# A change to a kernel

A Trainium2 kernel in Tile for eight cores. Each change is traced through the code before it is run; then its result is given, and at the end why.

## The inputs

From the reference program:

~~~python
D_MODEL = 2048
BATCH = 1
SEQ = 256
DEPTH = 1
GRID_W = 64
CTX_LEN = 256
MIX_WIDTH = D_MODEL
RWKV_WIDTH = D_MODEL // 2
RWKV_HEAD = 64
RWKV_HEADS = RWKV_WIDTH // RWKV_HEAD
W_LORA = 64
A_LORA = 64
G_LORA = 128
GMLP_WIDTH = MIX_WIDTH - RWKV_WIDTH
GMLP_GROUPS = 16
GMLP_GROUP = GMLP_WIDTH // GMLP_GROUPS
CHUNK = 128
D_FF = 5632
N_MOD = 9
RWKV_IN = 3 * RWKV_WIDTH + W_LORA + A_LORA + G_LORA
IN_WIDTH = RWKV_IN + 2 * GMLP_WIDTH
RWKV_SPLITS = (RWKV_WIDTH, 2 * RWKV_WIDTH, 3 * RWKV_WIDTH,
               3 * RWKV_WIDTH + W_LORA, 3 * RWKV_WIDTH + W_LORA + A_LORA)
ALPHA = (2.0 * DEPTH) ** 0.25
BETA = (8.0 * DEPTH) ** -0.25
LN_EPS = 1e-5
GN_EPS = 64e-5
kernel_name = "hymba_rwkv7_gmlp_macaron_deepnorm_dit"
_first_inputs = setup_float32
_narrow_inputs = setup_float32
~~~

The reference program's inputs, by name, type and shape, before any split over the cores:

~~~text
x: bfloat16 [1, 256, 2048]
c: bfloat16 [1, 2048]
ctx: bfloat16 [1, 256, 2048]
c_ctx: bfloat16 [2048]
w_ada: bfloat16 [1, 2048, 18432]
b_ada: bfloat16 [1, 18432]
ln_g: bfloat16 [1, 3, 2048]
ln_b: bfloat16 [1, 3, 2048]
ffn_a_wi: bfloat16 [1, 2048, 11264]
ffn_a_wo: bfloat16 [1, 5632, 2048]
ffn_b_wi: bfloat16 [1, 2048, 11264]
ffn_b_wo: bfloat16 [1, 5632, 2048]
w_in: bfloat16 [1, 2048, 5376]
mu_shift: bfloat16 [1, 3328]
w0: bfloat16 [1, 2, 1024]
w_up: bfloat16 [1, 2, 64, 1024]
a0: bfloat16 [1, 2, 1024]
a_up: bfloat16 [1, 2, 64, 1024]
g_up: bfloat16 [1, 128, 1024]
k_k: bfloat16 [1, 1024]
k_a: bfloat16 [1, 1024]
r_k: bfloat16 [1, 16, 64]
gn_g: bfloat16 [1, 1024]
gn_b: bfloat16 [1, 1024]
gm_ln_g: bfloat16 [1, 1024]
gm_ln_b: bfloat16 [1, 1024]
gm_ws: bfloat16 [1, 16, 128, 128]
gm_bs: bfloat16 [1, 16, 128]
w_out: bfloat16 [1, 2048, 2048]
~~~

## The kernel

This version passes the check below. Parts that the changes do not touch are left out, as marked.

~~~python
import ml_dtypes
import numpy as np
import concourse.bass as bass
from concourse import mybir
OP = mybir.AluOpType
AF = mybir.ActivationFunctionType
BF = mybir.dt.bfloat16
F32 = mybir.dt.float32
RG = [list(range(8))]
ALPHA = 2.0 ** 0.25
LN_EPS = 1e-5
GN_EPS = 64e-5
LOGW = -0.5 * float(np.exp(-0.5))
GELU_C = 0.7978845608028654
D = 2048
FF = 704
T = 256
def input_shard_spec():
    return {}
def _consts():
    p = np.arange(128)
    ident = np.eye(128)
    block = (p[:, None] // 64 == p[None, :] // 64) * 1.0
# ... lines 24 to 30 left out
    for s in range(6):
        same = (a[:, None] >> (s + 1)) == (j[None, :] >> (s + 1))
        up_p = ((a[:, None] >> s) & 1) == 1
        up_j = ((j[None, :] >> s) & 1) == 1
        lv.append((same & up_p & ~up_j, same & ~up_p & up_j))
    for low, upp in lv:
        masks.append(np.concatenate([low, upp], 1) * 1.0)
    masks.append(np.concatenate([lv[0][1], lv[0][0]], 1) * 1.0)
    cls = [(p % 4 == q) for q in range(4)] + [(p % 2 == 0), (p % 2 == 1)]
    cls = np.stack(cls, 1) * 1.0
# ... lines 41 to 43 left out
    arr = np.concatenate([ident, block, eq, cls, np.zeros((128, 2)), sel, ident - block / 64], 1)
    return arr.astype(ml_dtypes.bfloat16), np.concatenate(masks, 1).astype(ml_dtypes.bfloat16)
def kernel(tc, ins, outs):
    nc = tc.nc
    V, S, G, PE = nc.vector, nc.scalar, nc.gpsimd, nc.tensor
    psp = nc.sync.partition_id()
# ... lines 50 to 56 stand in the diff
                kw["tag"] = tag
            if bufs:
                kw["bufs"] = bufs
            return pool.tile(shape, dt, name=name, **kw)
        cnt = [0]
        def ps(tag, bufs, shape=(128, 512), dt=F32):
            cnt[0] += 1
            return pp.tile(list(shape), dt, name=f"ps{cnt[0]}", tag=tag, bufs=bufs)
        def pf():
            return ps("ffn", 2)
        def pd():
            return ps("dn", 2)
        def p1(dt=F32, n=512):
            return ps("s1", 4, (128, n), dt)
        def mm(out, lhsT, rhs, start, stop):
            PE.matmul(out, lhsT, rhs, start=start, stop=stop, skip_group_check=True)
        def tt(eng, out, a, b, op):
            eng.tensor_tensor(out, a, b, op=op)
# ... lines 75 to 80 left out
                cc.wait_inc(recv, inc, acquire=[out])
                return cc.last_trigger
        def xchg2(outs_, in_, compute, **kw):
# ... lines 84 to 93 stand in the diff
            i = nc.sync.dma_start(out=out, in_=in_)
            if len(recent) >= depth[0]:
                after(i, recent[-depth[0]])
            recent.append(i)
# ... lines 98 to 103 left out
        S.dma_start(out=cst[:], in_=cdram[:, :])
        ident = cst[:, 0:128]
        block = cst[:, 128:256]
        i64 = cst[:, 256:320]
        cls = cst[:, 320:326]
# ... lines 109 to 111 left out
        S.dma_start(out=cT[:, 0, :], in_=ins["c"][0].rearrange("(p k) -> p k", k=16))
        S.dma_start(out=cT[:, 1, :], in_=ins["c_ctx"].rearrange("(p k) -> p k", k=16))
        wada_v = ins["w_ada"][0].rearrange("(p k) n -> p k n", k=16)
        wada = {}
        def load_wada(j):
            ts_ = []
            for kh in range(2):
# ... lines 119 to 137 left out
        def load_wi(nm, grps):
            wi = ins[f"ffn_{nm}_wi"][0].rearrange("(k p) n -> p k n", p=128)
            w = {}
            for grp in grps:
                for kh in range(2):
                    ks = slice(kh * 8, kh * 8 + 8)
                    if grp < 2:
                        for q, off in (("g", 0), ("u", 5632)):
                            w[q, grp, kh] = st(f"w{q}{nm}{grp}{kh}", [128, 8, 256], tag=f"w{q}{grp}{kh}")
                            ld(w[q, grp, kh][:], wi[:, ks, bass.ds(psp * FF + off + grp * 256, 256)])
                    else:
                        t = st(f"wt{nm}{kh}", [128, 8, 384], tag=f"wt{kh}")
                        ld(t[:, :, 0:192], wi[:, ks, bass.ds(psp * FF + 512, 192)])
                        ld(t[:, :, 192:256], wi[:, ks, bass.ds(psp * FF + 5632 + 640, 64)])
                        ld(t[:, :, 256:384], wi[:, ks, bass.ds(psp * FF + 5632 + 512, 128)])
                        w["t", kh] = t
            return w
        def load_wo(nm):
            wo = ins[f"ffn_{nm}_wo"][0]
            o = []
            for kt in range(6):
                t = st(f"wo{nm}{kt}", [128, D], tag=f"wo{kt}")
                n = 128 if kt < 5 else 64
                if n == 64:
                    G.memset(t[64:128, :], 0.0)
                ld(t[0:n, :], wo[bass.ds(psp * FF + kt * 128, n), :])
                o.append(t)
            return o
        wA = load_wi("a", (0,))
# ... lines 167 to 213 left out
        def col(r):
            return prT[:, r:r + 1]
        def lng(l):
            return prT[:, 64 + l * 16:64 + l * 16 + 16]
        def lnb(l):
            return prT[:, 112 + l * 16:112 + l * 16 + 16]
# ... lines 220 to 234 left out
        for r, nm in ((39, "k_k"), (40, "k_a"), (42, "gn_g"), (43, "gn_b"), (18, "gm_ln_g"), (19, "gm_ln_b")):
# ... lines 236 to 238 left out
        for n, nm in enumerate(("ln_g", "ln_b")):
            S.dma_start(out=lnp[n * 48:n * 48 + 48, :], in_=ins[nm][0].rearrange("l (k p) -> (l k) p", p=128))
        modF = st("modF", [128, 9, 2, 16], F32)
        def do_mods(js, behind=None):
            n = len(js)
            own = st(f"mo{js[0]}", [128, n, 2, 2], F32)
            for jj, j in enumerate(js):
                pm = p1()
                for i in range(2):
                    for k in range(16):
                        mm(pm[:, i * 2:i * 2 + 2], wada[j][k // 8][:, k % 8, i * 128:i * 128 + 128], csb[:, :, k], k == 0, k == 15)
                bj = bT[:].rearrange("p (i j) -> p i j", j=9)[:, :, j:j + 1]
                i_ = V.tensor_tensor(own[:, jj], pm[:, 0:4].rearrange("p (i s) -> p i s", s=2), bj.broadcast_to([128, 2, 2]), op=OP.add)
                if behind is not None:
                    after(i_, behind)
                if j % 3 == 1:
                    V.tensor_scalar_add(own[:, jj], own[:, jj], 1.0)
            al = st(f"ma{js[0]}", [128, 8, n, 2, 2], F32)
            xchg(al[:], own[:], stream="mods", repeat="R p j i s -> S p R j i s")
            for jj, j in enumerate(js):
                for i in range(2):
                    V.tensor_copy(modF[:, j].rearrange("p s (r i) -> p s r i", i=2)[:, :, :, i],
                                  al[:, :, jj, i, :].rearrange("p r s -> p s r"))
        xT = {}
        xres = {}
        def do_transposes(s):
            xT[s] = st(f"xT_{s}", [128, 16, T], tag=f"h_{s}")
            for k in range(0, 16, 2):
                pt = ps("s1", 4, (128, 2, T), BF)
                for kk in range(2):
                    for b in range(2):
                        PE.transpose(pt[:, kk, b * 128:b * 128 + 128], xin[s][:, b, (k + kk) * 128:(k + kk + 1) * 128], ident)
                if k % 4 == 0:
                    V.tensor_copy(xT[s][:, k:k + 2, :], pt[:])
                else:
                    S.copy(xT[s][:, k:k + 2, :], pt[:])
            xres[s] = st(f"xres_{s}", [128, 16, 32])
            V.tensor_copy(xres[s][:], xT[s][:, :, bass.ds(pdve * 32, 32)])
        def modulate0(s):
            si = 0 if s == "x" else 1
            for k in range(16):
                V.tensor_scalar(xT[s][:, k, :], xT[s][:, k, :], modF[:, 1, si, k:k + 1],
                                modF[:, 0, si, k:k + 1], op0=OP.mult, op1=OP.add)
            return lambda k: xT[s][:, k, :].rearrange("p (r t) -> p r t", t=32)
        def silu_mul(nm, f, pq, n):
            a = st(f"act_{nm}{f}", [128, T], tag=f"act{f}")
            th = st(f"th_{nm}{f}", [128, T], F32, tag="th", bufs=2)
            up = pq[:, 256:512] if n == 128 else pq[64:128, 0:256]
            if n < 128:
                G.memset(a[n:128, :], 0.0)
            S.activation(th[0:n], pq[0:n, 0:256], AF.Tanh, scale=0.5)
            V.scalar_tensor_tensor(th[0:n], th[0:n], 1.0, pq[0:n, 0:256], op0=OP.add, op1=OP.mult)
            tt(V, a[0:n], th[0:n], up, OP.mult)
# ... lines 292 to 298 stand in the diff
                    for half, q in enumerate("gu"):
# ... lines 300 to 319 stand in the diff
                    for q in range(2):
                        dt_ = half * 8 + d2 * 2 + q
                        n = len(acts)
                        for kt in range(n):
                            mm(pq[:, q * 256:q * 256 + 256], o[kt][:, dt_ * 128:dt_ * 128 + 128], acts[kt][:], kt == 0, kt == n - 1)
                    for q in range(2):
                        dt_ = half * 8 + d2 * 2 + q
                        dst = part[:, half, :, d2 * 2 + q, :]
                        src = r3(pq[:, q * 256:q * 256 + 256])
                        if q == 0:
# ... lines 330 to 337 stand in the diff
            last_gate[0] = V.tensor_scalar_mul(gt[:], modF[:, 3 * m + 2, si, :], f / ALPHA)
            return gt
        def bt_(ap, n=16):
# ... lines 341 to 347 stand in the diff
            for half in range(2):
                hs = slice(half * 8, half * 8 + 8)
                pq = p1()
                for r in range(8):
                    mm(pq[:, 0:256], ident, got[half][:, r].rearrange("p d t -> p (d t)"), r == 0, r == 7)
# ... lines 353 to 360 stand in the diff
            tt(V, sm[:, 1], sm[:, 1], sm[:, 2], OP.subtract)
            S.activation(sm[:, 2], sm[:, 1], AF.Ln, bias=epsc[:, 0:1])
            S.activation(sm[:, 3], sm[:, 2], AF.Exp, scale=-0.5)
# ... lines 364 to 392 stand in the diff
        depth[0] = 3
        wA.update(load_wi("a", (1,)))
        load_x("ctx")
        wA.update(load_wi("a", (2,)))
        load_wada(2)
# ... lines 398 to 412 stand in the diff
        ld(mks[:].rearrange("p m d j -> p (m d j)"), mdram[:, :])
        def mask(i, n):
            return mks[:, i].unsqueeze(2).broadcast_to([128, 2, n, 64])
        wup = st("wup", [128, 2, 128])
        aup = st("aup", [128, 2, 128])
        gup = st("gup", [128, 128])
        G.memset(wup[:], 0.0)
        G.memset(aup[:], 0.0)
        ld(wup[0:64], ins["w_up"][0].rearrange("d l n -> l d n")[:, :, bass.ds(psp * 128, 128)])
        ld(aup[64:128], ins["a_up"][0].rearrange("d l n -> l d n")[:, :, bass.ds(psp * 128, 128)])
        ld(gup[:], ins["g_up"][0][:, bass.ds(psp * 128, 128)])
        for nm in ("wag", "k", "v", "r", "u", "v2"):
            load_win(nm)
        depth[0] = 1
        for j in (5, 6, 7, 8):
            load_wada(j)
        wsn = st("wsn", [128, 2, 128])
        ld(wsn[:], ins["gm_ws"][0].rearrange("g p q -> p g q")[:, bass.ds(psp * 2, 2), :])
        bs2 = st("bs2", [2, 128])
# ... lines 432 to 459 stand in the diff
            off = 128 if nm == "g" else 0
            for k in range(16):
                mm(r3(pq[:, 0:256]), w[:, k, off:off + 128], h(k), k == 0, k == 15)
            key = (nm, s)
            if s == "x":
                pad = st(f"pad_{nm}{s}", [128, 6, 66], tag="pad", bufs=2)
                G.memset(pad[:], 0.0)
                S.copy(pad[:, 1:5, 1:65], pq[:, 0:256].rearrange("p (r c) -> p r c", c=64))
                dg = diags[nm, s]
                views = [pad[:, 1:5, 1:65], pad[:, 1:5, 0:64], pad[:, 1:5, 2:66], pad[:, 0:4, 1:65], pad[:, 2:6, 1:65]]
            else:
                pad = st(f"pad_{nm}{s}", [128, 258], tag="pad", bufs=2)
                G.memset(pad[:], 0.0)
                S.copy(pad[:, 1:257], pq[:, 0:256])
                dg = diags[nm, s]
                views = [pad[:, 1:257], pad[:, 0:256], pad[:, 2:258]]
            o = pd()
            for n, v in enumerate(views):
                dst = o[:, 0:256].rearrange("p (r c) -> p r c", c=64) if s == "x" else o[:, 0:256]
                mm(dst, dg[:, n, :], v, n == 0, n == len(views) - 1)
            return o[:, 0:256]
        def bc2(ap):
            return ap.unsqueeze(1).broadcast_to([128, 2, T])
        def fl(t):
            return t.rearrange("p d t -> p (d t)")
        def prep(h, s, R):
            isx = s == "x"
            wk = lambda nm, shape, dt=F32: st(f"{nm}_{s}", shape, dt, tag=f"m_{nm}")
            keep = lambda nm, shape, dt=BF: st(f"{nm}_{s}", shape, dt, tag=f"k_{nm}_{s if nm in ('GT', 'H', 'eL') else ''}")
            wa = project(h, "wa", s)
            twa = wk("twa", [128, T], BF)
            S.activation(twa[0:64], wa[0:64], AF.Tanh)
            V.tensor_copy(twa[64:128], wa[64:128])
            k_ps = project(h, "k", s)
            xk = wk("xk", [128, T], BF)
            S.copy(xk[:], k_ps)
            kk = wk("kk", [128, T])
            V.tensor_scalar_mul(kk[:], k_ps, col(39))
# ... lines 498 to 518 stand in the diff
                mm(zw[:, d * 256:d * 256 + 256], wup[:, d, :], twa[:], True, True)
                mm(za[:, d * 256:d * 256 + 256], aup[:, d, :], twa[:], True, True)
            lw = wk("lw", [128, 2, T])
            ic = wk("ic", [128, 2, T])
# ... lines 523 to 528 stand in the diff
            mm(ss[:, 0:256], block, sq[:], True, True)
            nr = wk("nr", [128, T])
            V.tensor_scalar_max(nr[:], ss[:, 0:256], 1e-24)
# ... lines 532 to 537 stand in the diff
            R["eL"] = eL
            S.activation(eL[:], cf[:].rearrange("p d (c l) -> p d c l", l=64)[:, :, :, 63], AF.Exp)
            ex = wk("ex", [128, 2, T])
            tt(V, ex[:, 0, :], cf[:, 0, :], lw[:, 0, :], OP.subtract)
# ... lines 542 to 584 stand in the diff
            Ktt = keep("Ktt", [128, 2, 2, 128])
            pt = ps("s1", 4, (128, 4, 128), BF)
            for d in range(2):
                for b in range(2):
                    PE.transpose(pt[:, d * 2 + b, :], Ap[:, d, b * 128:b * 128 + 128], ident)
            for hh in range(2):
                V.tensor_copy(RHS[:, :, hh, :, 64:128], pt[:, :, hh * 64:hh * 64 + 64].rearrange("p (d b) k -> p d b k", d=2))
            pt = ps("s1", 4, (128, 8, 128), BF)
            for d in range(2):
                for b in range(2):
                    PE.transpose(pt[:, d * 2 + b, :], Bn[:, d, b * 128:b * 128 + 128], ident)
                    PE.transpose(pt[:, 4 + d * 2 + b, :], Kt[:, d, b * 128:b * 128 + 128], ident)
            S.copy(Bt[:].rearrange("p d b k -> p (d b) k"), pt[:, 0:4, :])
            S.copy(Ktt[:].rearrange("p d b k -> p (d b) k"), pt[:, 4:8, :])
            pt = ps("s1", 4, (128, 2, 128))
# ... lines 600 to 606 stand in the diff
                    bk = p1()
                    hs = slice(hh * 64, hh * 64 + 64)
                    for ti, (l, r) in enumerate(types):
                        for d in range(2):
                            for b in range(2):
                                c0 = ti * 256 + (d * 2 + b) * 64
                                for cp in range(2):
                                    t0 = b * 128 + cp * 64
                                    mm(bk[cp * 64:cp * 64 + 64, c0:c0 + 64], l[hs, d, t0:t0 + 64], r[hs, d, t0:t0 + 64], True, True)
                    banks.append(bk)
                return banks
            NT = wk("NT", [128, 2, 2, 2, 64], BF)
            LkT = wk("LkT", [128, 2, 2, 2, 64], BF)
            X = wk("X0", [128, 2, 2, 2, 64], BF)
            Q = wk("Q0", [128, 2, 2, 2, 64], BF)
# ... lines 622 to 626 left out
            for hh in range(2):
                tt(V, NT[:, :, hh], q4(bk[hh][:, 256:512]), mask(0, 2), OP.mult)
                tt(V, X[:, :, hh], q4(bk[hh][:, 0:256]), mask(2, 2), OP.mult)
# ... lines 630 to 635 stand in the diff
                bk = prods([(Kt, Ap), (Bn, Rt)])
# ... lines 637 to 642 stand in the diff
            else:
                bk = prods([(Kt, Ap)])
                for hh in range(2):
                    tt(V, LkT[:, :, hh], q4(bk[hh][:, 0:256]), mask(0, 2), OP.mult)
            cps = [(cp, slice(cp * 64, cp * 64 + 64)) for cp in range(2)]
            def each(out_ps, l, r, w=64, start=True):
                for u in range(8):
                    for cp, c in cps:
# ... lines 651 to 660 stand in the diff
            Xd = [X[:, d] for d in range(2)]
            Qd = [Q[:, d] for d in range(2)]
            def quad(out_ps, off, l, r, start):
                for u in range(4):
                    for cp, c in cps:
                        mm(out_ps[c, off + u * 64:off + u * 64 + 64], l[c, u // 2, u % 2, :], r[c, u // 2, u % 2, :], start, True)
            for s_ in range(1, 6):
                m1s = []
                for d in range(2):
                    m1p = p1()
                    quad(m1p, 0, NT[:, d], Xd[d], True)
                    M1 = st(f"M1_{s}{s_}{d}", [128, 2, 2, 64], tag=f"M1{d}")
# ... lines 673 to 678 stand in the diff
                    for cp, c in cps:
                        mm(xq[c, 0:256], i64[c], f1(Qd[d][c]), True, False)
                    quad(xq, 0, M1, Qd[d], False)
                    if s_ < 5:
                        Qn = st(f"Q{s_}_{s}{d}", [128, 2, 2, 64], tag=f"Q{d}", bufs=2)[:]
                        for cp, c in cps:
                            mm(xq[c, 256:512], i64[c], f1(Xd[d][c]), True, False)
                        quad(xq, 256, Qd[d], M1, False)
                        Xn = st(f"X{s_}_{s}{d}", [128, 2, 2, 64], tag=f"X{d}", bufs=2)[:]
                        V.tensor_copy(f1(Xn), xq[:, 256:512])
                        Xd[d] = Xn
                    else:
# ... lines 691 to 698 stand in the diff
                wp = p1()
                for u4 in range(4):
                    u = half * 4 + u4
# ... lines 702 to 707 stand in the diff
                gp_ = p1()
                for u in range(8):
                    d, b = u // 4, u % 2
                    db, hs = d * 2 + b, hsl(u)
                    mm(gp_[hs, db * 64:db * 64 + 64], WZ[c, u, 64:128], Bt[c, d, b, hs], True, True)
                    mm(gp_[hs, 256 + db * 64:256 + db * 64 + 64], Bt[c, d, b, hs], WZ[c, u, 0:64], True, False)
                    mm(gp_[hs, 256 + db * 64:256 + db * 64 + 64], Ktt[c, d, b, hs], Vt[c, b, hs], False, True)
                tt(V, GT[:, cp], gp_[:, 0:256].rearrange("p (u k) -> p u k", k=64), i64.unsqueeze(1).broadcast_to([128, 4, 64]), OP.add)
                ev = eL[:].rearrange("p d (b c) -> p d b c", c=2)[:, :, :, cp:cp + 1]
                for d in range(2):
# ... lines 718 to 723 stand in the diff
                for cp, c in cps:
                    bk_ = p1()
                    for u in range(8):
                        db, hs = (u // 4) * 2 + u % 2, hsl(u)
                        mm(bk_[hs, db * 64:db * 64 + 64], WZ[c, u, 64:128], u8(ArbT)(u)[c], True, True)
                    for hh in range(2):
                        hs = slice(hh * 64, hh * 64 + 64)
                        for b in range(2):
                            o = bk_[hs, 256 + b * 64:256 + b * 64 + 64]
                            for d in range(2):
                                u = d * 4 + hh * 2 + b
                                mm(o, WZ[c, u, 0:64], u8(ArbT)(u)[c], d == 0, False)
                                mm(o, Vt[c, b, hs], u8(ArkT)(u)[c], False, d == 1)
                    for d in range(2):
                        tt(V, PT[:, d, :, cp, :], bk_[:, d * 128:d * 128 + 128].rearrange("p (b t) -> p b t", t=64),
                           Rt[:, d, :].rearrange("p (b c t) -> p b c t", c=2, t=64)[:, :, cp, :], OP.add)
                    V.tensor_copy(YB[:, :, cp, :], bk_[:, 256:384].rearrange("p (b t) -> p b t", t=64))
                R["PT"], R["YB"] = PT, YB
            yield
        def gelu2(nm, src):
            x = st(f"gx_{nm}", [128, T], F32, tag="m_kk")
            S.copy(x[:], src)
            q = st(f"gq_{nm}", [128, T], F32, tag="m_nr")
            S.activation(q[:], src, AF.Square)
            V.tensor_scalar(q[:], q[:], 0.044715, 1.0, op0=OP.mult, op1=OP.add)
# ... lines 749 to 754 left out
        def gm_proj():
            for nm in ("v2", "u"):
                pq = pd()
# ... lines 758 to 760 left out
        mix1 = st("mix1", [128, T])
        def gm_mix():
            gcp = p1()
            mm(gcp[:, 0:256], center, gel["v2"][:], True, True)
            gsq = st("gsq", [128, T], tag="m_sq")
            S.activation(gsq[:], gcp[:, 0:256], AF.Square)
            gvp = p1()
            mm(gvp[:, 0:256], block, gsq[:], True, True)
            grs = st("grs", [128, T], F32, tag="m_nr")
            S.activation(grs[:], gvp[:, 0:256], AF.Ln, bias=epg[:], scale=1.0 / 64)
            S.activation(grs[:], grs[:], AF.Exp, scale=-0.5)
# ... lines 772 to 774 left out
            V.tensor_scalar(gzb[:], gz[:], col(18), col(19), op0=OP.mult, op1=OP.add)
            pt = ps("s1", 4, (128, 4, 128), BF)
            for g_ in range(2):
                PE.transpose(pt[:, g_, :], wsn[:, g_, :], ident)
                PE.transpose(pt[:, 2 + g_, :], gzb[:, g_ * 128:g_ * 128 + 128], ident)
            wsT = st("wsT", [128, 4, 128])
            V.tensor_copy(wsT[:], pt[:])
            mxp = p1()
            mm(mxp[:, 0:256].rearrange("p (b q) -> p b q", b=2), sel2, bs2[:].unsqueeze(1).broadcast_to([2, 2, 128]), True, False)
            for b in range(2):
                for g_ in range(2):
# ... lines 786 to 822 stand in the diff
            new = st(f"M_{nm}{d}{chunk}", [128, 64])
            if M.get(d) is None:
                V.tensor_copy(new[:], R["H"][:, cp, d, b, :])
            else:
                sp_ = p1()
                for hh in range(2):
                    hs = slice(hh * 64, hh * 64 + 64)
                    mm(sp_[hs, 0:64], R["GT"][hs, cp, d * 2 + b, :], M[d][hs, :], True, True)
                V.scalar_tensor_tensor(new[:], sp_[:, 0:64], R["eL"][:, d, chunk:chunk + 1], R["H"][:, cp, d, b, :],
                                       op0=OP.mult, op1=OP.add)
            M[d] = new
        for i in range(4):
            for d in range(2):
                step(d, i if d == 0 else 3 - i, Rc, "c")
        M0 = {}
        for i in range(4):
            for d in range(2):
                ch = i if d == 0 else 3 - i
                M0[d, ch] = M[d]
                if i < 3:
                    step(d, ch, Rx, "x")
        yp = p1()
        for ch in range(4):
            b, cp = ch // 2, ch % 2
            for hh in range(2):
                hs = slice(hh * 64, hh * 64 + 64)
                for d in range(2):
                    mm(yp[hs, ch * 64:ch * 64 + 64], M0[d, ch][hs, :], Rx["PT"][hs, d, b, cp, :], d == 0, d == 1)
        yy = st("yy", [128, T], F32, tag="m_kk")
        tt(V, yy[:], yp[:, 0:256], Rx["YB"][:].rearrange("p b c t -> p (b c t)"), OP.add)
        yyb = st("yyb", [128, T], tag="m_sq")
        S.activation(yyb[:], yy[:], AF.Square)
        gs_ = p1()
        mm(gs_[:, 0:256], block, yyb[:], True, True)
        gr = st("gr", [128, T], F32, tag="m_nr")
        S.activation(gr[:], gs_[:, 0:256], AF.Ln, bias=epsc[:, 1:2], scale=1.0 / 64)
        S.activation(gr[:], gr[:], AF.Exp, scale=-0.5)
        tt(V, yy[:], yy[:], Rx["g"][:], OP.mult)
# ... lines 861 to 880 stand in the diff
                PE.transpose(pt[q * 32:q * 32 + 32, i, :], ob[:, q * 4 + i, :], ident)
        fin = st("fin", [128, 512], tag="k_Ap_")
        V.tensor_copy(fin[:], pt[:].rearrange("p i c -> p (i c)"))
        fall = st("fall", [128, 8, 512], tag="in", bufs=2)
        xchg(fall[:], fin[:], repeat="R p c -> S p R c")
# ... lines 886 to 888 left out
~~~

## The check

Each version is built for the chip and then run in the instruction-level simulator with its race detector on. The run must end, and the outputs must be finite and agree with the reference within bounds. A version can fail by a data race, a semaphore race, a deadlock, NaN or inf, wrong values, a read of memory that it has not written, or a refusal by the build. The simulator fills memory that was never written with NaN and refuses most reads of bytes that still belong to an earlier tile. Tile gives a tile its slot at its first write; tiles of one tag take their slots in the order in which the code first writes them, while other ready work may be reordered; a deadlock over slots is found when the kernel is built. The race detector takes semaphore waits and drains, with what follows from them, as order. Queue order serves between TensorE's matmuls and transposes, except in the row-tile case below; on another engine it does not order a compute instruction's write after an earlier compute instruction's read, whatever the distance. It also counts as data races, when nothing orders them, two engines on one PSUM bank and 32-partition quadrant, reads included; two matmuls from different row tiles of one tiling mode into one bank and quadrant; and two Pool instructions in which different Q7 cores both read or both write the same 16 partitions, the cores being counted from each operand's start partition. A wait on an engine's compute instruction covers its earlier compute instructions. Most reads of SBUF or PSUM bytes last written under another tensor's name are refused, padding included.

## Change 1, to the kernel above

~~~diff
--- before.py
+++ after.py
@@ -50,7 +50,9 @@
     pact = nc.scalar.partition_id()
     pdve = nc.vector.partition_id()
     SYNC = mybir.DependencyInfo(mybir.DependencyClass.Sync, mybir.DependencyReason.DATA)
-    with tc.sbuf_pool(name="sb", bufs=1) as pool, tc.psum_pool(name="ps", bufs=1) as pp:
+    ET = mybir.EngineType
+    with tc.sbuf_pool(name="sb", bufs=1) as pool, tc.psum_pool(name="ps", bufs=1) as pp, \
+            tc.manual_schedule(engines={ET.PE, ET.DVE, ET.Activation}):
         def st(name, shape, dt=BF, tag=None, bufs=None):
             kw = {}
             if tag:
@@ -84,10 +86,22 @@
             with tc.collective(replica_groups=RG, shared_outs=outs_, sems=2) as cc:
                 incs = []
                 for half in range(2):
-                    compute(half)
+                    yield from compute(half)
                     incs.append(cc.remote_dma_broadcast_einops(outs_[half], in_(half), remote_sem=cc.sems[half], **kw))
                 for half in range(2):
                     cc.wait_inc(cc.sems[half], incs[half], acquire=[outs_[half]])
+        def run(g, label=None):
+            for x in g:
+                if label is not None and x == label:
+                    return
+        def weave(main, filler, every=1, label=None):
+            n = 0
+            for x in main:
+                if label is not None and x == label:
+                    return
+                n += 1
+                if n % every == 0:
+                    next(filler, None)
         recent = []
         depth = [2]
         def ld(out, in_):
@@ -292,7 +306,7 @@
             return a
         def r3(ap):
             return ap.rearrange("p (r t) -> p r t", t=32)
-        def up_pair(w, h, nm, grp):
+        def up_pair(w, h, nm, grp, acts):
             pqs = [pf(), pf()]
             for kh in range(2):
                 for f in range(2):
@@ -300,20 +314,29 @@
                         for k in range(8):
                             mm(r3(pqs[f][:, half * 256:half * 256 + 256]), w[q, grp, kh][:, k, f * 128:f * 128 + 128],
                                h(kh * 8 + k), kh == 0 and k == 0 and half == 0, kh == 1 and k == 7)
-            return [silu_mul(nm, grp * 2 + f, pqs[f], 128) for f in range(2)]
-        def up_last(w, h, nm):
+                    if kh == 1:
+                        acts.append(silu_mul(nm, grp * 2 + f, pqs[f], 128))
+                    yield
+            yield "pair"
+        def up_last(w, h, nm, acts):
             pq = pf()
             for half in range(2):
                 for k in range(16):
                     mm(r3(pq[:, half * 256:half * 256 + 256]), w["t", k // 8][:, k % 8, half * 256:half * 256 + 128], h(k), k == 0, k == 15)
-            a4 = silu_mul(nm, 4, pq, 128)
+                yield
+            acts.append(silu_mul(nm, 4, pq, 128))
             pq = pf()
             for k in range(16):
                 mm(r3(pq[:, 0:256]), w["t", k // 8][:, k % 8, 128:256], h(k), k == 0, k == 15)
-            return [a4, silu_mul(nm, 5, pq, 64)]
-        def down(o, acts, gate, nm, hs):
+            acts.append(silu_mul(nm, 5, pq, 64))
+            yield
+        def up(w, h, nm, acts):
+            yield from up_pair(w, h, nm, 0, acts)
+            yield from up_pair(w, h, nm, 1, acts)
+            yield from up_last(w, h, nm, acts)
+        def down(o, acts, gate, nm, hs, got):
             part = st(f"part_{nm}", [128, 2, 8, 8, 32], tag=f"h_{hs}")
-            got = [st(f"got_{nm}{half}", [128, 8, 8, 32], tag=f"got{half}") for half in range(2)]
+            got += [st(f"got_{nm}{half}", [128, 8, 8, 32], tag=f"got{half}") for half in range(2)]
             def compute(half):
                 for d2 in range(4):
                     pq = pd()
@@ -330,8 +353,8 @@
                             S.activation(dst, src, AF.Copy, scale=gate[:, dt_:dt_ + 1])
                         else:
                             V.tensor_scalar_mul(dst, src, gate[:, dt_:dt_ + 1])
-            xchg2([g[:] for g in got], lambda half: part[:, half], compute, rearrange="R p S d t -> S p R d t")
-            return got
+                    yield
+            yield from xchg2([g[:] for g in got], lambda half: part[:, half], compute, rearrange="R p S d t -> S p R d t")
         last_gate = [None]
         def gates(m, si, f, nm):
             gt = st(f"gt_{nm}", [128, 16], F32)
@@ -341,7 +364,7 @@
             return ap.unsqueeze(2).broadcast_to([128, n, 32])
         def bm_(ap, n=16):
             return ap.unsqueeze(1).broadcast_to([128, n, 32])
-        def lnorm(got, res, nm):
+        def lnorm(got, res, nm, out):
             y = st(f"y_{nm}", [128, 16, 32], F32, tag="m_lw")
             yb = st(f"yb_{nm}", [128, 16, 2, 32], tag="m_ex")
             stp = p1()
@@ -353,8 +376,10 @@
                 tt(V, y[:, hs], r3(pq[:, 0:256]), res[:, hs], OP.add)
                 S.activation(yb[:, hs, 1, :], y[:, hs], AF.Square)
                 V.tensor_copy(yb[:, hs, 0, :], y[:, hs])
+                yield
             for k in range(16):
                 mm(stp[:, 0:64], onesb[:], yb[:, k].rearrange("p a t -> p (a t)"), k == 0, k == 15)
+            yield
             sm = st(f"sm_{nm}", [128, 4, 32], F32, tag="sm")
             V.tensor_scalar_mul(sm[:, 0:2], stp[:, 0:64].rearrange("p (a t) -> p a t", a=2), 1.0 / D)
             tt(V, sm[:, 2], sm[:, 0], sm[:, 0], OP.mult)
@@ -364,29 +389,63 @@
             for half in range(2):
                 hs = slice(half * 8, half * 8 + 8)
                 tt(V, y[:, hs], y[:, hs], bm_(sm[:, 0], 8), OP.subtract)
+                if half == 1:
+                    yield
+            for half in range(2):
+                hs = slice(half * 8, half * 8 + 8)
                 tt(V, y[:, hs], y[:, hs], bm_(sm[:, 3], 8), OP.mult)
-            return y
+                out.append(y[:, hs])
+                yield
         def affine_coef(l, si, nm, m):
             ab = st(f"ab_{nm}", [128, 2, 16], F32)
             tt(V, ab[:, 0], lng(l), modF[:, 3 * m + 1, si, :], OP.mult)
             tt(V, ab[:, 1], lnb(l), modF[:, 3 * m + 1, si, :], OP.mult)
             tt(V, ab[:, 1], ab[:, 1], modF[:, 3 * m, si, :], OP.add)
             return ab
-        def affine_next(z, ab, hs_, nm):
+        def ln_next(got, res, nm0, ab, hs_, nm, out):
             own = st(f"ho_{nm}", [128, 16, 32], tag="ho")
             tm = st(f"tm_{nm}", [128, 16, 32], F32, tag="m_cf")
             h = st(f"h_{nm}", [128, 2, 8, 8, 32], tag=f"h_{hs_}")
+            zs = []
+            ln = lnorm(got, res, nm0, zs)
             def compute(half):
+                for _ in ln:
+                    yield
+                    if len(zs) > half:
+                        break
                 hs = slice(half * 8, half * 8 + 8)
-                tt(V, tm[:, hs], z[:, hs], bt_(ab[:, 0, hs], 8), OP.mult)
+                tt(V, tm[:, hs], zs[half], bt_(ab[:, 0, hs], 8), OP.mult)
                 tt(V, own[:, hs], tm[:, hs], bt_(ab[:, 1, hs], 8), OP.add)
-            xchg2([h[:, 0], h[:, 1]], lambda half: own[:, half * 8:half * 8 + 8], compute, repeat="R p d t -> S p R d t")
-            return lambda k: h[:, k // 8, :, k % 8, :]
+                yield
+            yield from xchg2([h[:, 0], h[:, 1]], lambda half: own[:, half * 8:half * 8 + 8], compute, repeat="R p d t -> S p R d t")
+            out["z"] = zs
+            out["h"] = lambda k: h[:, k // 8, :, k % 8, :]
+            yield
         def residual(z, l, nm):
             res = st(f"res_{nm}", [128, 16, 32], F32, tag="resx")
-            tt(G, res[:], z[:], bt_(lng(l)), OP.mult)
+            for half in range(2):
+                hs = slice(half * 8, half * 8 + 8)
+                tt(G, res[:, hs], z[half], bt_(lng(l)[:, hs], 8), OP.mult)
             tt(G, res[:], res[:], bt_(lnb(l)), OP.add)
             return res
+        diag = {}
+        def make_diag(nm, row, kinds):
+            t = st(f"dg_{nm}_{len(kinds)}", [128, 5, 128], tag=f"dg_{nm}")
+            om = st(f"om_{nm}_{len(kinds)}", [128, len(kinds) + 1], F32)
+            V.tensor_scalar(om[:, 0:1], col(row), -1.0, 1.0, op0=OP.mult, op1=OP.add)
+            for n, q in enumerate(kinds):
+                tt(V, om[:, n + 1:n + 2], col(row), cls[:, q:q + 1], OP.mult)
+            for n in range(len(kinds) + 1):
+                G.tensor_scalar(t[:, n, :], ident, om[:, n:n + 1], None, op0=OP.mult)
+            return t
+        rows = {"r": 30, "k": 31, "v": 32, "wa": 33, "g": 34}
+        diags = {}
+        def diags_x():
+            for nm in ("wa", "k", "v", "r", "g"):
+                diags[nm, "x"] = make_diag(nm, rows[nm], (0, 1, 2, 3))
+        def diags_ctx():
+            for nm in ("wa", "k", "v"):
+                diags[nm, "ctx"] = make_diag(nm, rows[nm], (4, 5))
         do_mods((0, 1))
         do_transposes("x")
         hx0 = modulate0("x")
@@ -398,15 +457,19 @@
         woA = load_wo("a")
         load_wada(3)
         load_wada(4)
-        ax = up_pair(wA, hx0, "ax", 0)
+        ax, ac, gotx, gotc = [], [], [], []
+        upx, upc = up(wA, hx0, "ax", ax), None
+        run(upx, "pair")
         do_transposes("ctx")
-        ax += up_pair(wA, hx0, "ax", 1)
+        run(upx, "pair")
         hc0 = modulate0("ctx")
-        ax += up_last(wA, hx0, "ax")
+        run(upx)
         params()
+        diags_x()
         do_mods((2,))
-        ac = up_pair(wA, hc0, "ac", 0)
-        gotx = down(woA, ax, gates(0, 0, 0.25, "ax"), "ax", "x")
+        upc = up(wA, hc0, "ac", ac)
+        run(upc, "pair")
+        run(down(woA, ax, gates(0, 0, 0.25, "ax"), "ax", "x", gotx))
         do_mods((3, 4), last_gate[0])
         depth[0] = 2
         mks = st("mks", [128, 9, 2, 64])
@@ -432,28 +495,11 @@
         ld(bs2[:], ins["gm_bs"][0][bass.ds(psp * 2, 2), :])
         ab1x = affine_coef(0, 0, "1x", 1)
         ab1c = affine_coef(0, 1, "1c", 1)
-        zx = lnorm(gotx, xres["x"], "ax")
-        h1x = affine_next(zx, ab1x, "x", "1x")
-        ac += up_pair(wA, hc0, "ac", 1)
-        ac += up_last(wA, hc0, "ac")
-        diag = {}
-        def make_diag(nm, row, kinds):
-            t = st(f"dg_{nm}_{len(kinds)}", [128, 5, 128], tag=f"dg_{nm}")
-            om = st(f"om_{nm}_{len(kinds)}", [128, len(kinds) + 1], F32)
-            V.tensor_scalar(om[:, 0:1], col(row), -1.0, 1.0, op0=OP.mult, op1=OP.add)
-            for n, q in enumerate(kinds):
-                tt(V, om[:, n + 1:n + 2], col(row), cls[:, q:q + 1], OP.mult)
-            for n in range(len(kinds) + 1):
-                G.tensor_scalar(t[:, n, :], ident, om[:, n:n + 1], None, op0=OP.mult)
-            return t
-        rows = {"r": 30, "k": 31, "v": 32, "wa": 33, "g": 34}
-        diags = {}
-        def diags_x():
-            for nm in ("wa", "k", "v", "r", "g"):
-                diags[nm, "x"] = make_diag(nm, rows[nm], (0, 1, 2, 3))
-        def diags_ctx():
-            for nm in ("wa", "k", "v"):
-                diags[nm, "ctx"] = make_diag(nm, rows[nm], (4, 5))
+        run(upc, "pair")
+        LX = {}
+        weave(ln_next(gotx, xres["x"], "ax", ab1x, "x", "1x", LX), upc, 2)
+        run(upc)
+        h1x = LX["h"]
         def project(h, nm, s):
             pq = pd()
             w = win["wag" if nm in ("wa", "g") else nm]
@@ -498,21 +544,7 @@
             v_ps = project(h, "v", s)
             xv = keep("xv", [128, T])
             S.copy(xv[:], v_ps)
-            yield
-            if isx:
-                r_ps = project(h, "r", s)
-                xr = wk("xr", [128, T], BF)
-                S.copy(xr[:], r_ps)
-                g_ps = project(h, "g", s)
-                sg = wk("sg", [128, T])
-                S.activation(sg[:], g_ps, AF.Tanh, scale=0.5)
-                sgb = wk("sgb", [128, T], BF)
-                V.tensor_scalar(sgb[:], sg[:], 0.5, 0.5, op0=OP.mult, op1=OP.add)
-                gp = pd()
-                mm(gp[:, 0:256], gup[:], sgb[:], True, True)
-                R["g"] = keep("gg", [128, T])
-                S.copy(R["g"][:], gp[:, 0:256])
-            yield
+            yield "A"
             zw = p1()
             za = p1()
             for d in range(2):
@@ -523,6 +555,7 @@
             for d in range(2):
                 S.activation(lw[:, d, :], zw[:, d * 256:d * 256 + 256], AF.Tanh, bias=hb[:, d:d + 1], scale=0.5)
                 S.activation(ic[:, d, :], za[:, d * 256:d * 256 + 256], AF.Tanh, bias=hb[:, 2 + d:3 + d], scale=0.5)
+            yield
             sq = wk("sq", [128, T], BF)
             S.activation(sq[:], kk[:], AF.Square)
             ss = p1()
@@ -532,6 +565,7 @@
             S.activation(nr[:], nr[:], AF.Ln)
             S.activation(nr[:], nr[:], AF.Exp, scale=-0.5)
             V.tensor_scalar(fl(lw[:]), fl(lw[:]), 1.0, LOGW, op0=OP.add, op1=OP.mult)
+            yield
             cf = wk("cf", [128, 2, T])
             V.tensor_tensor_scan(fl(cf[:]), smask[:].rearrange("p a b -> p (a b)"), fl(lw[:]), 0.0, OP.mult, OP.add)
             eL = keep("eL", [128, 2, 4], F32)
@@ -542,43 +576,28 @@
             c1 = cf[:, 1, :].rearrange("p (c l) -> p c l", l=64)
             tt(V, ex[:, 1, :].rearrange("p (c l) -> p c l", l=64), c1[:, :, 63:64].broadcast_to([128, 4, 64]), c1, OP.subtract)
             tt(V, cf[:, 1, :], ex[:, 1, :], lw[:, 1, :], OP.add)
+            yield
             en = wk("en", [128, 2, T], BF)
             exb = wk("exb", [128, 2, T], BF)
             S.activation(fl(en[:]), fl(cf[:]), AF.Exp, scale=-1.0)
             S.activation(fl(exb[:]), fl(ex[:]), AF.Exp)
-            if isx:
-                ei = wk("ei", [128, 2, T], BF)
-                S.activation(fl(ei[:]), fl(cf[:]), AF.Exp)
             kkb = wk("kkb", [128, T], BF)
             tt(V, kkb[:], kk[:], nr[:], OP.mult)
             icn = wk("icn", [128, 2, T], BF)
             kdf = wk("kdf", [128, 2, T], BF)
             V.tensor_scalar(fl(icn[:]), fl(ic[:]), -0.5, -0.5, op0=OP.mult, op1=OP.add)
             V.tensor_scalar(fl(kdf[:]), fl(ic[:]), kac[:, 0:1], kac[:, 1:2], op0=OP.mult, op1=OP.add)
+            yield
             Ap = keep("Ap", [128, 2, T])
             tt(V, Ap[:], bc2(kkb[:]), exb[:], OP.mult)
             Bn = keep("Bn", [128, 2, T])
             tt(V, icn[:], bc2(kkb[:]), icn[:], OP.mult)
             tt(V, fl(Bn[:]), fl(icn[:]), fl(en[:]), OP.mult)
+            yield
             tt(V, kdf[:], kdf[:], bc2(xk[:]), OP.mult)
             Kt = keep("Kt", [128, 2, T])
             tt(V, fl(Kt[:]), fl(kdf[:]), fl(en[:]), OP.mult)
-            if isx:
-                Rt = keep("Rt", [128, 2, T])
-                tt(V, Rt[:], bc2(xr[:]), ei[:], OP.mult)
-                rb = st("rb", [128, T], F32, tag="m_sg")
-                tt(G, rb[:], kdf[:, 0, :], kdf[:, 1, :], OP.add)
-                rbb = wk("rbb", [128, T], BF)
-                V.tensor_scalar_mul(xr[:], xr[:], col(41))
-                tt(G, rbb[:], rb[:], xr[:], OP.mult)
-                bp = p1()
-                mm(bp[:, 0:256], block, rbb[:], True, True)
-                c2 = keep("c2", [128, T])
-                tt(V, c2[:], bp[:, 0:256], xv[:], OP.mult)
-                V.tensor_scalar_add(c2[:], c2[:], col(43))
-                tt(V, c2[:], c2[:], R["g"][:], OP.mult)
-                V.tensor_scalar_mul(R["g"][:], R["g"][:], col(42))
-                R["c2"] = c2
+            yield
             RHS = keep("RHS", [128, 2, 2, 2, 128])
             Vt = keep("Vt", [128, 2, 128])
             Bt = keep("Bt", [128, 2, 2, 128])
@@ -600,7 +619,38 @@
             for b in range(2):
                 mm(pt[:, b, :], xv[:, b * 128:b * 128 + 128], center, True, True)
             S.copy(Vt[:], pt[:])
-            yield
+            yield "B"
+            if isx:
+                r_ps = project(h, "r", s)
+                xr = wk("xr", [128, T], BF)
+                S.copy(xr[:], r_ps)
+                g_ps = project(h, "g", s)
+                sg = wk("sg", [128, T])
+                S.activation(sg[:], g_ps, AF.Tanh, scale=0.5)
+                sgb = wk("sgb", [128, T], BF)
+                V.tensor_scalar(sgb[:], sg[:], 0.5, 0.5, op0=OP.mult, op1=OP.add)
+                gp = pd()
+                mm(gp[:, 0:256], gup[:], sgb[:], True, True)
+                R["g"] = keep("gg", [128, T])
+                S.copy(R["g"][:], gp[:, 0:256])
+                ei = wk("ei", [128, 2, T], BF)
+                S.activation(fl(ei[:]), fl(cf[:]), AF.Exp)
+                Rt = keep("Rt", [128, 2, T])
+                tt(V, Rt[:], bc2(xr[:]), ei[:], OP.mult)
+                rb = st("rb", [128, T], F32, tag="m_sg")
+                tt(G, rb[:], kdf[:, 0, :], kdf[:, 1, :], OP.add)
+                rbb = wk("rbb", [128, T], BF)
+                V.tensor_scalar_mul(xr[:], xr[:], col(41))
+                tt(G, rbb[:], rb[:], xr[:], OP.mult)
+                bp = p1()
+                mm(bp[:, 0:256], block, rbb[:], True, True)
+                c2 = keep("c2", [128, T])
+                tt(V, c2[:], bp[:, 0:256], xv[:], OP.mult)
+                V.tensor_scalar_add(c2[:], c2[:], col(43))
+                tt(V, c2[:], c2[:], R["g"][:], OP.mult)
+                V.tensor_scalar_mul(R["g"][:], R["g"][:], col(42))
+                R["c2"] = c2
+            yield "C"
             def prods(types):
                 banks = []
                 for hh in range(2):
@@ -630,6 +680,7 @@
                 tt(V, Q[:, :, hh], q4(bk[hh][:, 256:512]), mask(8, 2), OP.mult)
             tt(V, v8(X[:]), v8(X[:]), i64b, OP.add)
             tt(V, v8(Q[:]), v8(Q[:]), i64b, OP.add)
+            yield
             if isx:
                 ArbT = keep("ArbT", [128, 2, 2, 2, 64])
                 ArkT = keep("ArkT", [128, 2, 2, 2, 64])
@@ -637,6 +688,7 @@
                 for hh in range(2):
                     tt(V, LkT[:, :, hh], q4(bk[hh][:, 0:256]), mask(0, 2), OP.mult)
                     tt(V, ArbT[:, :, hh], q4(bk[hh][:, 256:512]), mask(1, 2), OP.mult)
+                yield
                 bk = prods([(Kt, Rt)])
                 for hh in range(2):
                     tt(V, ArkT[:, :, hh], q4(bk[hh][:, 0:256]), mask(1, 2), OP.mult)
@@ -651,10 +703,11 @@
                         mm(out_ps[c, u * w:u * w + w], l(u)[c], r(u)[c], start, True)
             u8 = lambda t: (lambda u: t[:, u // 4, (u // 2) % 2, u % 2, :])
             hsl = lambda u: slice(((u // 2) % 2) * 64, ((u // 2) % 2) * 64 + 64)
+            yield
             lv_ps = p1()
             each(lv_ps, u8(LkT), lambda u: Vt[:, u % 2, hsl(u)])
             S.copy(RHS[:].rearrange("p d h b k -> p (d h b) k")[:, :, 0:64], lv_ps[:].rearrange("p (u k) -> p u k", k=64))
-            yield
+            yield "D"
             QT = st(f"QT_{s}", [128, 2, 2, 2, 64], tag="m_LkT")
             f1 = lambda t: t.rearrange("p h b j -> p (h b j)")
             f2 = lambda t: t.rearrange("p h b j -> p (h b) j")
@@ -673,6 +726,7 @@
                     tt(V, f2(M1[:]), m1p[:, 0:256].rearrange("p (u j) -> p u j", j=64),
                        mks[:, 2 + s_, d:d + 1, :].broadcast_to([128, 4, 64]), OP.mult)
                     m1s.append(M1)
+                yield
                 for d in range(2):
                     M1 = m1s[d][:]
                     xq = p1()
@@ -691,8 +745,9 @@
                         Qn = QT[:, d]
                     S.copy(f1(Qn), xq[:, 0:256])
                     Qd[d] = Qn
+                yield
             Q = QT
-            yield
+            yield "E"
             RH = RHS[:].rearrange("p d h b k -> p (d h b) k")
             WZ = keep("WZ", [128, 8, 128])
             for half in range(2):
@@ -702,6 +757,7 @@
                     for cp, c in cps:
                         mm(wp[c, u4 * 128:u4 * 128 + 128], u8(Q)(u)[c], RH[c, u, :], True, True)
                 (V.tensor_copy if half else S.copy)(WZ[:, half * 4:half * 4 + 4, :].rearrange("p u k -> p (u k)"), wp[:])
+            yield
             GT = keep("GT", [128, 2, 4, 64])
             H = keep("H", [128, 2, 2, 2, 64])
             for cp, c in cps:
@@ -718,6 +774,7 @@
                     tt(V, H[:, cp, d], gp_[:, 256 + d * 128:256 + d * 128 + 128].rearrange("p (u k) -> p u k", k=64),
                        ev[:, d].broadcast_to([128, 2, 64]), OP.mult)
             R["GT"], R["H"] = GT, H
+            yield "F"
             if isx:
                 PT = Rt[:].rearrange("p d (b c t) -> p d b c t", c=2, t=64)
                 YB = keep("YB", [128, 2, 2, 64], F32)
@@ -786,37 +843,33 @@
                     gs = slice(g_ * 64, g_ * 64 + 64)
                     mm(mxp[gs, b * 128:b * 128 + 128], wsT[:, 2 + b, gs], wsT[:, g_, :], False, True)
             V.scalar_tensor_tensor(mix1[:], mxp[:, 0:256], 0.5, gel["u"][:], op0=OP.mult, op1=OP.mult)
-        Rx, Rc = {}, {}
-        diags_x()
+        Rx, Rc, LC = {}, {}, {}
         px = prep(h1x, "x", Rx)
-        next(px)
-        gotc = down(woA, ac, gates(0, 1, 0.25, "ac"), "ac", "ctx")
-        next(px)
-        next(px)
-        next(px)
-        zc = lnorm(gotc, xres["ctx"], "ac")
-        h1c = affine_next(zc, ab1c, "ctx", "1c")
+        run(px, "A")
+        weave(down(woA, ac, gates(0, 1, 0.25, "ac"), "ac", "ctx", gotc), px)
+        run(px, "C")
+        lnc = ln_next(gotc, xres["ctx"], "ac", ab1c, "ctx", "1c", LC)
+        weave(px, lnc, 1, "D")
+        weave(lnc, px, 1)
         gm_proj()
-        next(px)
-        diags_ctx()
-        pc = prep(h1c, "ctx", Rc)
-        next(pc)
-        do_mods((5,))
-        do_mods((6, 7, 8))
-        wB = load_wi("b", (0, 1, 2))
-        woB = load_wo("b")
         wout = {}
         for n in range(2):
             wout[n] = st(f"wout{n}", [128, D], tag="wada", bufs=4)
             ld(wout[n][:], ins["w_out"][0][bass.ds(psp * 128 + n * 1024, 128), :])
-        next(pc)
-        next(pc)
-        next(px)
-        x1 = residual(zx, 0, "1x")
-        next(pc)
-        next(pc)
+        depth[0] = 3
+        wB = load_wi("b", (0, 1, 2))
+        woB = load_wo("b")
+        diags_ctx()
+        pc = prep(LC["h"], "ctx", Rc)
+        weave(pc, px, 1, "A")
+        weave(pc, px, 1, "B")
+        run(px)
+        do_mods((5,))
+        do_mods((6, 7, 8))
+        run(pc, "D")
         gm_mix()
-        next(pc)
+        run(pc)
+        x1 = residual(LX["z"], 0, "1x")
         M = {}
         def step(d, chunk, R, nm):
             b, cp = chunk // 2, chunk % 2
@@ -861,20 +914,22 @@
         tt(V, yy[:], yy[:], gr[:], OP.mult)
         mix0 = st("mix0", [128, T])
         tt(V, mix0[:], yy[:], Rx["c2"][:], OP.add)
-        goto = down([wout[1], wout[0]], [mix1, mix0], gates(1, 0, 1.0, "wo"), "wo", "x")
+        goto, L2 = [], {}
         ab2 = affine_coef(1, 0, "2x", 2)
-        z2 = lnorm(goto, x1, "wo")
-        h2 = affine_next(z2, ab2, "x", "2x")
-        x2 = residual(z2, 1, "2x")
-        ab = up_pair(wB, h2, "bx", 0)
-        ab += up_pair(wB, h2, "bx", 1)
-        ab += up_last(wB, h2, "bx")
-        gotb = down(woB, ab, gates(2, 0, 0.25, "bx"), "bx", "x")
-        z3 = lnorm(gotb, x2, "bx")
+        run(down([wout[1], wout[0]], [mix1, mix0], gates(1, 0, 1.0, "wo"), "wo", "x", goto))
+        run(ln_next(goto, x1, "wo", ab2, "x", "2x", L2))
+        h2 = L2["h"]
+        ab, gotb, z3 = [], [], []
+        run(up(wB, h2, "bx", ab))
+        x2 = residual(L2["z"], 1, "2x")
+        run(down(woB, ab, gates(2, 0, 0.25, "bx"), "bx", "x", gotb))
+        run(lnorm(gotb, x2, "bx", z3))
         ob = st("ob", [128, 16, 32], tag="ho")
         tm = st("tm3", [128, 16, 32], F32, tag="m_cf")
-        tt(V, tm[:], z3[:], bt_(lng(2)), OP.mult)
-        tt(V, ob[:], tm[:], bt_(lnb(2)), OP.add)
+        for half in range(2):
+            hs = slice(half * 8, half * 8 + 8)
+            tt(V, tm[:, hs], z3[half], bt_(lng(2)[:, hs], 8), OP.mult)
+            tt(V, ob[:, hs], tm[:, hs], bt_(lnb(2)[:, hs], 8), OP.add)
         pt = ps("s1", 4, (128, 4, 128), BF)
         for q in range(4):
             for i in range(4):
~~~

### Trace

1. Hunks in order.
   - Hunk 1 wraps everything in `tc.manual_schedule(engines={ET.PE, ET.DVE, ET.Activation})`; the pool keeps `bufs=1`.
   - Hunk 2 makes `xchg2` a generator and adds `run` and `weave`.
   - Hunk 3 makes `up_pair`, `up_last` and `down` generators (PSUM tags `ffn` 2, `dn` 2; SBUF tags `act0`..`act5`, `h_*`, `got0/1`) and adds `up`.
   - Hunk 4 splits `lnorm` and replaces `affine_next` with `ln_next` (tags `m_lw`, `m_ex`, `m_cf`, `ho`, `sm`); `residual` goes by halves; `make_diag` moves up.
   - Hunk 5 reorders the first FFN: `upx`, `upc`, `diags_x`, `down` for x.
   - Hunk 6 weaves the x layer norm with `upc`.
   - Hunks in `prep` move the r and g projections after "B" and add yields and labels.
   - The driver hunks weave `px`, `pc`, `down` and `lnc`, and move `load_wi("b")`, `do_mods((5,))` and `x1`.
   - The tail uses `run` and halves for `z3`.

2. Generator mechanics. Does `return` inside `run` lose the generator? `upx`, `upc`, `px` and `pc` stay bound to names, so leaving the `for` does not close them. `yield from up_pair` passes "pair" outward, so the first `run(upx, "pair")` ends after group 0 and the second after group 1; the plain `run(upx)` finishes `up_last`. `acts` receives f = 0, 1, 2, 3, 4, 5 in that order, as `down` needs. This holds together.

3. `up_pair` values. In the `kh == 1` pass, f=0 has had its 16 k steps for both halves before `silu_mul` reads `pqs[0]`; f=1 goes to `pqs[1]`, a different bank. The start flag is set only at `kh == 0 and k == 0 and half == 0`, one bank clear per tile. By the Trainium skill's PSUM page the other half's first matmul then finds its bits clear and overwrites, so the sums stand.

4. Label counting for `px`. `down` yields 4 times per half, 8 in all. After "A", `px` yields: after `ic` (1), after `lw` (2), after `cf` (3), after `kdf` (4), after `Bn` (5), after `Kt` (6), "B" (7), "C" (8). The eighth `next` therefore consumes "C", and `run(px, "C")` never sees that label and runs `px` to its end. Is that wrong? `weave(px, lnc, 1, "D")` then makes no trips, `weave(lnc, px, 1)` runs `lnc` alone, and `next(filler, None)` tolerates exhaustion. Only overlap is lost; `Rx` is complete, and no x tile of `k_Ap_`, `k_RHS_` or `m_*` still awaits tracing when `pc` takes those tags.

5. Collectives left open across yields: while `down` or `ln_next` stands inside `tc.collective`, the fillers are `upc` and `px`, neither of which opens another collective. `do_mods`, which does, is called outside them. No nesting arises.

6. `residual(LX["z"], ...)` is now traced after `px` and `pc`, yet `y_ax` holds tag `m_lw`, which `lw` of `px` wants. Does that lock? The reader is a `G` instruction, and Pool is not in the manual set; its inputs `zs`, `lng` and `lnb` are ready early and `resx` is free, so Pool can run it while DVE and ACT wait. Nothing printed stops that read.

7. Slots of `act{f}` under the fixed order. `silu_mul` has `a = st(f"act_{nm}{f}", [128, T], tag=f"act{f}")`, without `bufs`, from a pool with `bufs=1`. So `act_ax0` and `act_ac0` share one slot, and so do `act_ax1` and `act_ac1`. The driver reads:
   `run(upx)`, `params()`, `diags_x()`, `do_mods((2,))`, `upc = up(wA, hc0, "ac", ac)`, `run(upc, "pair")`, `run(down(woA, ax, gates(0, 0, 0.25, "ax"), "ax", "x", gotx))`.
   The ac pair, including its `silu_mul`, is thus traced before the ax `down`, which reads `acts[0]` = `act_ax0` in every output column block. Can the write of `act_ac0` precede those reads? No: the slot is released only after all accessors of `act_ax0`, down to the matmul with kt=0 of the last block, half 1, d2=3, q=1.

8. By hand on the three ordered engines.
   - PE: ac group 0 needs two `ffn` banks. These were last held by `up_last` of ax, whose `silu_mul` reads sit earlier in DVE order, so they free. PE finishes the pair and goes on to `down` of ax.
   - ACT: the `Tanh` for ac f=0 and f=1 writes `th`, which has two buffers. The first two are available once the ax users are done.
   - DVE: the `scalar_tensor_tensor` on `th` for f=0 runs, then `tt(V, a[0:n], th[0:n], up, OP.mult)` writes `act_ac0` and waits for the release of `act_ax0`.
   - Behind that on DVE, in code order: f=1's two ops, then `gates(0, 0, 0.25, "ax")`, that is `V.tensor_scalar_mul(gt[:], ...)`, then the q=1 evacuations `V.tensor_scalar_mul(dst, src, ...)`.
   - PE in `down`: d2=0 takes `dn` bank 0, d2=1 takes bank 1, d2=2 needs a third `dn` tile while the tag has two. Bank 0 is released after its ACT copy (q=0) and its DVE copy (q=1). The ACT copy needs `gate`, written on DVE behind the blocked `tt`; the DVE copy is itself behind it.
   So PE stops at d2=2 of half 0 with 6 of 8 blocks unread, DVE waits for those reads, and ACT waits for `gt`. The circle is closed.

9. Could anything break it? The earlier code also traced the ac pair before the ax `down`, but there DVE was free to issue `gates` and the evacuations ahead of the blocked `tt`, and the slot came free. Naming DVE, PE and Activation in `manual_schedule` takes that freedom away, if the name means that those engines keep the written order; the printed lines do not define the call, but the rewriting of the code into `weave` and label steps, which sets the order by hand, supports that reading. Pool alone stays free and holds no part of this circle. Slots for `act0` cannot swap order, since tiles of one tag are first written in code order and ax came first.

10. Remaining places, briefly. `make_diag` for x now runs after `params()` and uses `col(row)` from there. `out["z"]` and `z3` each hold two slices of their `y`, and `residual` and the tail index them by half with matching `hs`. In `ln_next`, `compute(0)` breaks when `zs` has one entry and `compute(1)` continues the same generator, so `zs[half]` exists each time.

11. Weighing. Steps 2 to 6 and 10 close. Step 8 does not depend on timing: with the three engines in code order, the write of `act_ac0` on DVE waits for matmuls that need the DVE evacuations after it. The forecast is a slot deadlock, expected when the kernel is built; the doubt left is the exact meaning of the scheduling call.

Verdict before the run: it deadlocks (chance of passing: 7 in 100).

### Result

The version deadlocked.

~~~text
concourse.bass_interp.DeadlockException: Deadlock detected!
Tile act_ac5_1287 (needed by I-1289, InstMemset from kernel.py::302) is waiting for a slot of tag 'act5' of pool 'sb' (bufs=1); all of that tag's slots are held by act_ax5_640.
Tile pad_vx_1377 (needed by I-1378, InstMemset from kernel.py::512) is waiting for a slot of tag 'pad' of pool 'sb' (bufs=2); all of that tag's slots are held by pad_kx_1347, pad_wax_1318.
Tile wob5_2421 (needed by I-2422, InstMemset from kernel.py::176) is waiting for a slot of tag 'wo5' of pool 'sb' (bufs=1); all of that tag's slots are held by woa5_355.
Tile ps32_869 (needed by I-870, InstMatmult from kernel.py::74) is waiting for a slot of tag 'dn' of pool 'ps' (bufs=2); all of that tag's slots are held by ps30_839, ps31_854.
Tile win_k_1055 (needed by I-1056, InstDMACopy from kernel.py::108) is waiting for a slot of tag 'wada' of pool 'sb' (bufs=4); all of that tag's slots are held by wada30_358, wada31_360, wada40_362, wada41_364.
Tile act_ac0_805 (needed by I-809, InstTensorTensor from kernel.py::76) is waiting for a slot of tag 'act0' of pool 'sb' (bufs=1); all of that tag's slots are held by act_ax0_416.
If the tiles on a line above must be live at the same time, raise bufs= for their tag or give some of them another tag.
Core 0, ins I-829, InstTensorScalarPtr from kernel.py::304 deadlocked waiting for instruction I-809, InstTensorTensor from kernel.py::76 to start in instruction I-829
Core 0, ins I-830, InstTensorTensor from kernel.py::76 deadlocked waiting for instruction I-829, InstTensorScalarPtr from kernel.py::304 to complete in instruction I-830
Core 0, ins I-832, InstTensorScalarPtr from kernel.py::361 deadlocked waiting for instruction I-830, InstTensorTensor from kernel.py::76 to start in instruction I-832
Core 0, ins I-852, InstActivation from kernel.py::353 deadlocked waiting for instruction I-832, InstTensorScalarPtr from kernel.py::361 to complete in instruction I-852
[cut]
~~~

## Trying a fix

Step 8 found it: I-809 waits for `act_ax0_416`, I-832 is `gates` behind it, I-852 the gated ACT copy, and `ps32_869` lacks a `dn` bank. Both ac `silu_mul` calls must follow the ax `down`; only the matmul-only half of the pair may precede it, without extra space.

~~~diff
--- before.py
+++ after.py
@@ -469,6 +469,8 @@
         do_mods((2,))
         upc = up(wA, hc0, "ac", ac)
+        next(upc)
+        next(upc)
+        run(down(woA, ax, gates(0, 0, 0.25, "ax"), "ax", "x", gotx))
         run(upc, "pair")
-        run(down(woA, ax, gates(0, 0, 0.25, "ax"), "ax", "x", gotx))
         do_mods((3, 4), last_gate[0])
         depth[0] = 2
~~~

Two `next` calls trace only the `kh == 0` matmuls, which fill two `ffn` banks; `down` uses `dn` banks. DVE then meets `gates` and the evacuations before any write of `act_ac0`. Space is unchanged. The main risk is a fault further on that this stop hid: the late `residual` that holds `m_lw`, the earlier `wout` loads, or tags in left-out lines of `gm_mix`. A pass is more likely than not. Chance of passing: 72 in 100.

The patched version passed the check.

The run confirms that the patched order ends in this check; it was not run on a chip. The patch cures the circle for the check, giving up the lead of the `kh == 1` matmuls and both `silu_mul` calls. "Both ac `silu_mul` calls must follow the ax `down`" is too strong even without extra space: in DVE order they need only follow the copies that free the two `dn` banks for its last blocks, those up to half 1, d2=1. The `kh == 1` matmuls could also precede it if their `silu_mul` calls were split off. With space to spare, the message also offers more `bufs=`.

## Why change 1 failed

The deciding rule is that DVE, one of the engines named in `tc.manual_schedule`, keeps code order, so a write that waits for a slot holds every later DVE instruction. It comes from the message's "to start" wait between two DVE instructions. Before the change the same pair also came before the ax `down`, but DVE could issue the gate and the copies first, and the slot came free.

On a chip. The build stops while the instructions are being ordered, so no program exists and nothing reaches a chip.

The trace in hindsight. Steps 7 and 8 decided it, and the message bears out their circle.

Step 9 is false in "Pool alone stays free": the set names PE, DVE and Activation, so the sync engine, which issues `ld`, is also outside it.

Step 1 is false in its numbering: its "Hunk 3" spans the third to fifth printed hunks; "Hunk 4 splits `lnorm`", but its signature changes in the sixth printed hunk; "Hunk 5" and "Hunk 6" are the ninth and tenth.

The patched version still traces `residual` after `px` and `pc` and passes, which bears out step 6 on `m_lw`.

To carry over. When engines are pinned to code order, check each tag whose next tile is first written before the last reads of the tile holding its slot, and ask whether those reads need later work on the writing engine.
